# A change to a kernel

A Trainium2 kernel in raw Bass. Each change is traced through the code before it is run; then its result is given, and at the end why.

## The inputs

From the reference program:

~~~python
D_MODEL = 1024
BATCH = 1
SEQ = 256
DEPTH = 2
D_MIX = D_MODEL
CONV_W = D_MIX // 4
CONV_K = 31
POOL_W = D_MIX // 4
POOL_WINDOWS = (2, 4, 8, 16)
POOL_G = 4
POOL_GW = POOL_W // POOL_G
HEAD_DIM = 64
ATTN_W = D_MIX // 2
N_HEADS = ATTN_W // HEAD_DIM
IDX_HEADS = 4
IDX_DIM = 64
TOPK_MAX = 256
Q_BLOCK = 128
ROPE_THETA = 10000.0
PLE_DIM = 256
EPS = 1e-6
SPLITS = (CONV_W, CONV_W, CONV_W,
          POOL_W, POOL_W,
          ATTN_W, ATTN_W, ATTN_W, ATTN_W,
          IDX_HEADS * IDX_DIM, IDX_DIM, IDX_HEADS)
D_IN = 3 * CONV_W + 2 * POOL_W + 4 * ATTN_W + IDX_HEADS * IDX_DIM + IDX_DIM + IDX_HEADS
CTX_LEN = 256
GRID_W = 64
NEG_INF = -1e30
GLA_HEADS = 6
GLA_DK = 32
GLA_DV = 64
GLA_LOWRANK = 16
GLA_TAU = 16.0
GLA_CHUNK = 16
ROPE_BASE = 10000.0
SC_WIDTH = 256
SC_GROUPS = 4
NA_HEADS = 6
NA_DH = 64
NA_WIN_ROWS = 8
NA_WIN_COLS = 16
FFN_DIM = 2816
GLA_QK = GLA_HEADS * GLA_DK
GLA_V = GLA_HEADS * GLA_DV
NA_W = NA_HEADS * NA_DH
_drawn_inputs = setup_inputs
def setup_inputs(seed=0):
    out = dict(first_inputs(seed))
    for name, value in second_inputs(seed + 1).items():
        if name != "x":
            out[name + "_2"] = value
    return out
def setup_inputs(seed=0):
    import zlib
    import numpy as np
    out = dict(_drawn_inputs(seed))
    spreads = {}
    factors = {'conv_dw_b': 4.73,
     'conv_ln_b': 8.0,
     'conv_pw_b': 5.814,
     'pool_b': 6.271,
     'gla_wg2_fw_2': 2.916,
     'gla_bg_fw_2': 8.0,
     'gla_wg2_bw_2': 2.872,
     'gla_bg_bw_2': 8.0,
     'gla_norm_g_2': 6.386,
     'sc_conv_b_2': 8.0,
     'na_rpb_2': 64.0,
     'ffn_conv_b_2': 7.119,
     'norm_ffn_g_2': 2.962}
    for name, (base, spread) in spreads.items():
        noise = np.random.default_rng([zlib.crc32(name.encode()), seed]).standard_normal(out[name].shape)
        drawn = base * np.exp(spread * noise) if base else spread * noise
        out[name] = __import__('jax').numpy.asarray(drawn.astype(out[name].dtype))
    for name, factor in factors.items():
        out[name] = (out[name] * factor).astype(out[name].dtype)
    return out
~~~

## The kernel

This version passes the check below. Parts that the changes do not touch are left out, as marked.

~~~python
from contextlib import ExitStack
import numpy as np
import concourse.bass as bass
from concourse import mybir
F32 = mybir.dt.float32
F32R = mybir.dt.float32r
ALU = mybir.AluOpType
ACT = mybir.ActivationFunctionType
AX_X = mybir.AxisListType.X
P = 128
T = 256
TC = 512
TT = T // P
D = 1024
KS = D // P
DEPTH = 2
# ... lines 17 to 30 left out
FFN = 2816
FT = FFN // P
# ... lines 33 to 40 left out
VW = 384
def param_columns():
    cols, at = {}, 0
    def add(name, n):
# ... lines 45 to 62 left out
def unit_widths():
    w, plain = [], []
    def add(widths):
# ... lines 66 to 101 left out
def build(nc, ws, prm, cc, c1, c2, xt, ptin, mat1, bv1, wgp, nab, out):
    with ExitStack() as ctx:
        sems = {}
        def S(name):
            if name not in sems:
                sems[name] = ctx.enter_context(nc.semaphore(name))
            return sems[name]
        def sb(stack, name, shape, dt=F32):
            return stack.enter_context(nc.sbuf_tensor(name, shape, dt))
        X = sb(ctx, "X", [P, KS, TC])
        NHI = sb(ctx, "NHI", [P, KS, TC], F32R)
        NLO = sb(ctx, "NLO", [P, KS, TC], F32R)
# ... lines 114 to 118 left out
        MOD = sb(ctx, "MOD", [P, DEPTH, 48, 2])
        GM = sb(ctx, "GM", [P, KS, 2])
        CV2 = sb(ctx, "CV2", [P, KS, 2])
        ROWS = sb(ctx, "ROWS", [2, 512])
        def cst(name):
            a, n = CC[name]
            return CST[:, a:a + n]
# ... lines 126 to 128 left out
        st = ExitStack()
# ... lines 130 to 155 left out
        SG = sb(st, "SG", [P, 2, T])
        Y1 = sb(st, "Y1", [P, KS, T])
        MS1 = sb(st, "MS1", [P, 4, T])
# ... lines 159 to 163 left out
        st = ExitStack()
# ... lines 165 to 176 left out
        OM = sb(st, "OM", [P, 4, TC])
        st.close()
        st = ExitStack()
# ... lines 180 to 187 left out
        st = ExitStack()
        SQ2 = sb(st, "SQ2", [P, KS, TC])
        TB2 = sb(st, "TB2", [P, KS, TC])
        MS2 = sb(st, "MS2", [P, 4, TC])
        st.close()
        st = ExitStack()
# ... lines 194 to 199 stand in the diff
            a, n = C1[name]
            return K1[:, a:a + n]
# ... lines 202 to 204 left out
        def bc(ap, n):
            return ap.unsqueeze(1).broadcast_to([ap.shape[0], n, ap.shape[1]])
        def bl(ap, n):
            return ap.unsqueeze(2).broadcast_to([ap.shape[0], ap.shape[1], n])
        def half(h):
            return slice(64 * (h % 2), 64 * (h % 2) + 64)
# ... lines 211 to 216 left out
        class Side:
            def __init__(self, eng, name):
                self.eng, self.name, self.seen, self.u, self.tile = eng, name, {}, 0, 0
            def nth(self, name, k=1):
                self.seen[name] = self.seen.get(name, 0) + k
                return self.seen[name]
            def next_tile(self):
                self.tile += 1
                return (self.tile - 1) % 4
# ... lines 226 to 231 left out
        SH1, SC1, G1, SH2, SC2, G2 = (KS * i for i in range(6))
        block = ctx.enter_context(nc.Block())
        @block.sync
        def _(sp):
# ... lines 236 to 243 left out
            sp.wait_ge(S("x_new"), KS * (DEPTH + 2))
            sp.dma_start(out, X[:, :, 0:T]).then_inc(S("stored"), 16)
            sp.wait_ge(S("stored"), 16)
        @block.gpsimd
        def _(pool):
# ... lines 249 to 262 left out
            pool.wait_ge(S("y_split"), me.nth("y_split", KS * DEPTH))
            for l in range(DEPTH):
                pool.wait_ge(S("x_split"), me.nth("x_split", KS))
# ... lines 266 to 275 left out
                pool.wait_ge(S("y_split"), me.nth("y_split", 5))
# ... lines 277 to 282 left out
                pool.wait_ge(S("y_split"), me.nth("y_split", 3))
                pool.wait_ge(S("x_split"), me.nth("x_split", KS))
        @block.tensor
        def _(pe):
            me = Side(pe, "pe")
            held, made = {}, {}
            def read_by(b, freed):
                made[freed] = made.get(freed, 0) + 1
                held[b] = (S(freed), made[freed])
            def unit():
                u = me.u
                me.u += 1
                k = SPLIT_NO[u]
                pe.wait_ge(S("lo_ready"), k + 1)
                return WHI[:, k % SPL, :], WLO[:, k % SPL, :]
# ... lines 298 to 309 left out
            def columns(b):
                pe.wait_ge(S("rows_copied"), me.nth("rows_copied"))
                for j in range(4):
                    ins = nc.tensor.matmul(bank[b][:, 2 * j:2 * j + 2], ROWS[:, j * P:(j + 1) * P], cst("ident")[0:2, 0:2],
# ... lines 314 to 320 stand in the diff
                o = bank[b][:, 0:n]
# ... lines 322 to 327 stand in the diff
                    nc.tensor.matmul(o, hi[:, w], xl, start=False, stop=False)
                    ins = nc.tensor.matmul(o, lo[:, w], xh, start=False, stop=(s == slabs - 1))
                    if s % 8 == 7 and s != slabs - 1:
# ... lines 331 to 337 stand in the diff
                for u in range(4):
# ... lines 339 to 344 stand in the diff
                            nc.tensor.matmul(o, xh, hi[:, c], start=(s == 0), stop=False)
                            nc.tensor.matmul(o, xl, hi[:, c], start=False, stop=False)
                            ins = nc.tensor.matmul(o, xh, lo[:, c], start=False, stop=(s == 7))
                    ins.then_inc(S("unit_done"), 1)
                for b in range(tts):
                    read_by(b, "v_freed")
            def x_lat(s):
# ... lines 352 to 366 stand in the diff
                    if i < n:
                        if i % 2 in held:
                            pe.wait_ge(*held[i % 2])
                        score(items[i], bank[i % 2]).then_inc(S("s_ready"), 1)
                        read_by(i % 2, "s_freed")
                    if between is not None:
# ... lines 373 to 383 left out
                    if i >= 3:
# ... lines 385 to 392 left out
                        if ends_pair(it, uc):
                            ins.then_inc(S("pv_done"), 1)
                            read_by(b, "o_freed")
                        else:
                            ins.then_inc(S("pv_done"), 1)
# ... lines 398 to 412 stand in the diff
                    if b in held:
                        pe.wait_ge(*held[b])
# ... lines 415 to 417 left out
                    read_by(b, "rot_freed")
# ... lines 419 to 476 left out
                for src, given, freed in ((CV, "conv_ready", "xc_ready"), (CT, "conv_sq", "cvar_eps")):
                    pe.wait_ge(S(given), me.nth(given))
# ... lines 479 to 497 left out
                pe.wait_ge(S("y_split"), me.nth("y_split", KS))
# ... lines 499 to 501 left out
                for u in range(2):
                    hi, lo = unit()
                    for j in range(4):
                        b = me.next_tile()
                        if b in held:
                            pe.wait_ge(*held[b])
                        for k in range(2):
                            w = slice((2 * j + k) * P, (2 * j + k + 1) * P)
                            nc.tensor.matmul(bank[b][:, 0:T], hi[:, w], PLEH[:, 0, k, :], start=(k == 0), stop=False)
                            nc.tensor.matmul(bank[b][:, 0:T], hi[:, w], PLEH[:, 1, k, :], start=False, stop=False)
                            ins = nc.tensor.matmul(bank[b][:, 0:T], lo[:, w], PLEH[:, 0, k, :], start=False, stop=(k == 1))
# ... lines 513 to 537 stand in the diff
                    lat = name in LAT_ONLY and not uc
                    fm(KS, T if lat else TC, x_lat if lat else x_all, "z_freed")
                pe.wait_ge(S("ld_c2"), 16 * 2 * (l + 1))
                pe.wait_ge(S("z_freed"), me.nth("z_freed", NZ2))
                for t in range(3):
# ... lines 543 to 546 left out
                    read_by(t % 2, "rot_freed")
# ... lines 548 to 658 left out
                def pv2(j, it, bk):
                    h, qt, nk, own = it
                    o, k0 = (T, 2) if own else (0, 0)
                    for kt in range(nk // P):
                        ins = nc.tensor.matmul(bk[half(h), o + qt * P:o + (qt + 1) * P],
                                               V2[:, k0 + kt, VW + h * 64:VW + (h + 1) * 64],
# ... lines 665 to 687 stand in the diff
            split = 0
            def A(out, in_, func=ACT.Copy, **kw):
                return nc.scalar.activation(out, in_, func, **kw)
# ... lines 691 to 702 left out
            def rest(n=1):
                for _ in range(n):
                    me.u += 1
                    split_to(me.u + AHEAD)
            def plain(n):
                me.u += n
            def ahead():
                split_to(me.u + AHEAD)
# ... lines 711 to 716 stand in the diff
                    act.wait_ge(S("cols_ready"), me.nth("cols_ready"))
# ... lines 718 to 730 stand in the diff
                    A(NHI[:, s, o:o + n], src[:, s, 0:n]).then_inc(S("xh_ready"), 1)
            def softmax(items, lbuf, pbuf, ptbuf, stb, scale, done, between=None):
                n = len(items)
                for i in range(n + 2):
                    if i < n:
                        k, nk = i % 3, items[i][2]
                        act.wait_ge(S("l_ready"), me.nth("l_ready"))
                        A(pbuf[:, k, 0:nk], lbuf[:, k, 0:nk], ACT.Exp, bias=stb[:, k, 1:2], scale=scale,
                          accum_out=stb[:, k, 2:3]).then_inc(S("e_ready"), 1)
                    if between is not None:
# ... lines 741 to 751 left out
            act.dma_start(X[:, :, 0:T], xt[:, :, 0:T]).then_inc(S("ld_x"), 16)
            act.wait_ge(S("ld_prm"), 16)
# ... lines 754 to 760 stand in the diff
                ahead()
                split_hi(T, Y1, 0, "t_ready")
                copy_rows(6, first_u)
                rest(4)
                for t in range(NZ1):
                    unit()
                    A(Z[:, t, :], bank[me.next_tile()][:, 0:T], ACT.Identity, bias=prm_col(f"bin{l}", t)).then_inc(S("z_freed"), 1)
                    if t == 12:
                        for qt in range(TT):
                            act.wait_ge(S("wi_ready"), me.nth("wi_ready"))
                            A(WI[:, qt, :], bank[6 + qt][:, 0:IDXH]).then_inc(S("wi_freed"), 1)
                    if 15 <= t < 19:
                        for i in (2 * (t - 15), 2 * (t - 15) + 1):
# ... lines 774 to 777 left out
                            A(RL[:, i % 2, 0:nk], bank[6 + i % 2][:, 0:nk], ACT.Relu, scale=HD ** -0.5).then_inc(S("idx_freed"), 1)
                    if t == 19:
                        act.wait_ge(S("rl_used"), me.nth("rl_used", 2))
                        act.wait_ge(S("z_freed"), me.nth("z_freed", 20))
                        A(SG[:], Z[:, Z1["glu"]:Z1["glu"] + 2, :], ACT.Sigmoid).then_inc(S("glu_ready"), 1)
# ... lines 783 to 794 left out
                for m in range(2):
                    act.wait_ge(S("pw_ready"), me.nth("pw_ready"))
                    A(Y1[:, 2 + m, :], bank[2 + m][:, 0:T], ACT.Identity, bias=PB[:, m:m + 1],
# ... lines 798 to 807 stand in the diff
                    ins = A(CV[:, k, :], CV[:, k, :], ACT.Silu, bias=prm_col(f"lnb{l}", k), scale=prm_col(f"lng{l}", k))
                ins.then_inc(S("conv_silu"), 1)
                plain(3 * ROW_U)
                copy_rows(6, me.u)
                for m in range(2):
                    act.wait_ge(S("pw_ready"), me.nth("pw_ready"))
                    A(Y1[:, m, :], bank[m][:, 0:T], ACT.Identity, bias=prm_col(f"pwb{l}", m)).then_inc(S("pw_freed"), 1)
                ahead()
                split_hi(T, Y1, 0, "y_ready", range(2))
                act.wait_ge(S("ld_p1"), 16 * 3 * (l + 1))
                A(PLEH[:, 0, :, :], PIN[:]).then_inc(S("ple_hi"), 1)
                rest(KS)
                me.tile += KS
                split_hi(T, X, T, "wo_freed")
                for u in range(2):
                    for j in range(4):
                        if j == 3:
                            unit()
                        else:
                            act.wait_ge(S("ple_ready"), me.nth("ple_ready"))
                        A(Y1[:, 4 * u + j, :], bank[me.next_tile()][:, 0:T]).then_inc(S("ple_freed"), 1)
# ... lines 829 to 841 stand in the diff
            act.wait_ge(S("x_split"), me.nth("x_split", KS * DEPTH))
            act.wait_ge(S("y_split"), me.nth("y_split", KS * DEPTH))
            act.wait_ge(S("pw_freed"), me.nth("pw_freed", 4 * DEPTH))
            for l in range(DEPTH):
                uc = l < DEPTH - 1
# ... lines 847 to 859 stand in the diff
                for v in range(2):
                    unit(4)
                    for t in range(4):
                        A(V2[:, t, v * VW:(v + 1) * VW], bank[t][:, 0:VW]).then_inc(S("v_freed"), 1)
                for i, name in enumerate(TILES2):
                    unit()
                    w = T if name in LAT_ONLY and not uc else TC
                    z, g = ZB[:, i, 0:w], bank[me.next_tile()][:, 0:w]
                    if name == "glr":
                        ins = A(z, g, ACT.Identity, bias=cst("glrone"))
# ... lines 870 to 874 left out
                for i in range(4):
                    act.wait_ge(S("gate_ready"), me.nth("gate_ready"))
                    g = gate_part(GTA, i)
                    A(g, bank[2 + i % 2][:, 0:VW].rearrange("p (t k) -> p t k", t=2), ACT.Abs).then_inc(S("act_chain"), 1)
                    act.wait_ge(S("act_chain"), me.nth("act_chain"))
                    A(g, g, ACT.Exp, scale=-1.0).then_inc(S("act_chain"), 1)
                    act.wait_ge(S("act_chain"), me.nth("act_chain"))
                    A(g, g, ACT.Ln, bias=1.0).then_inc(S("gln_ready"), 1)
# ... lines 883 to 885 left out
                for h in range(GH):
# ... lines 887 to 891 left out
                    for w in range(2):
                        act.wait_ge(S("kq_ready"), me.nth("kq_ready"))
                        A(KQ[:, w, :], bank[w][:], scale=1.0 if w == 0 else GDK ** -0.5).then_inc(S("kq_freed"), 1)
                    for d in range(2):
# ... lines 896 to 898 left out
                        A(E0[r, T:TC], EY[r, d, T:TC], ACT.Exp, scale=-1.0, bias=BM[r, d, 4:5]).then_inc(S("e0_ready"), 1)
                        act.wait_ge(S("e0_ready"), me.nth("e0_ready"))
                        act.wait_ge(S("ex_ready"), me.nth("ex_ready"))
                        A(EY[:, d, :], EX[:], ACT.Exp).then_inc(S("ey_ready"), 1)
# ... lines 903 to 910 left out
                    A(A0[:].rearrange("p a t -> p (a t)"), bank[1][:]).then_inc(S("ax_freed"), 1)
# ... lines 912 to 921 stand in the diff
                act.wait_ge(S("dec_ready"), me.nth("dec_ready", 2))
                for k in range(2):
                    act.wait_ge(S("yo_ready"), me.nth("yo_ready"))
                    A(NHI[:, 3 + k, 0:n], ZB[:, Z2["scx"] + k, 0:n]).then_inc(S("xh_ready"), 1)
                act.wait_ge(S("y_split"), me.nth("y_split", 5))
                def done2(it):
                    if ends_pair(it, uc):
# ... lines 929 to 931 left out
                        A(NHI[:, 5 + k, 0:n], OY[:, k, 0:n]).then_inc(S("xh_ready"), 1)
                if l == 0:
                    act.wait_ge(S("o_freed"), me.nth("o_freed", 4 * DEPTH))
# ... lines 935 to 950 stand in the diff
                for p in range(FT + 2):
                    if p < FT:
                        for w in range(2):
                            unit()
                            j = w * FT + p
                            if w == 0 and p >= 3:
                                act.wait_ge(S("hid_split"), me.nth("hid_split"))
                            A(CF[:, w, p % 3, 0:n], bank[me.next_tile()][:, 0:n], ACT.Identity,
                              bias=prm_col(f"fb{l}", j), scale=prm_col(f"fw{l}", 2 * FT + j)).then_inc(S("centre_ready"), 1)
                    if 1 <= p < FT + 1:
                        act.wait_ge(S("up_freed"), me.nth("up_freed", 2))
                        A(CF[:, 0, (p - 1) % 3, 0:n], CF[:, 0, (p - 1) % 3, 0:n], ACT.Silu).then_inc(S("fsilu_ready"), 1)
                    if p >= 2:
# ... lines 964 to 973 stand in the diff
            V = nc.vector
            split = 0
            def split_to(n):
                nonlocal split
                while split < min(n, NU):
# ... lines 979 to 984 left out
                    V.tensor_tensor(WLO[:, k % SPL, 0:w], RAWB[:, u % RAW, 0:w], WHI[:, k % SPL, 0:w].bitcast(F32),
                                    ALU.subtract).then_inc(S("lo_ready"), 1)
            def rest(n=1):
                for _ in range(n):
                    me.u += 1
                    split_to(me.u + AHEAD)
# ... lines 991 to 994 left out
            def unit(n=1):
# ... lines 996 to 1013 stand in the diff
                    dve.wait_ge(S("xh_ready"), me.nth("xh_ready"))
                    V.tensor_tensor(NLO[:, s, o:o + n], src[:, s, 0:n], NHI[:, s, o:o + n].bitcast(F32), ALU.subtract).then_inc(S(done), 1)
            def modulation(b):
# ... lines 1017 to 1019 left out
                V.tensor_tensor(MOD[:, l, first:first + 4, :], bank[b][:, 0:8].rearrange("p (j c) -> p j c", c=2),
                                bl(prm_col(f"bada{l}", first, 4), 2), ALU.add).then_inc(S("mod_done"), 1)
            taken = [0]
            def softmax(items, bias, lbuf, pbuf, stb, scale, between=None):
                n = len(items)
                for i in range(n + 1):
                    if i < n:
# ... lines 1027 to 1037 left out
                        V.tensor_scalar(stb[:, k, 1:2], stb[:, k, 0:1], -scale, None, ALU.mult).then_inc(S("l_ready"), 1)
# ... lines 1039 to 1053 left out
            for l in range(DEPTH):
                dve.wait_ge(S("ld_p1"), 16 * 3 * (l + 1))
                stats(T, MS1)
                for s in range(KS):
                    V.scalar_tensor_tensor(Y1[:, s, :], X[:, s, 0:T], prm_col(f"norm{l}", s), MS1[:, 3, :],
                                           ALU.mult, ALU.mult).then_inc(S("t_ready"), 1)
# ... lines 1060 to 1094 left out
                        V.tensor_tensor(sc, sc, causal, ALU.add).then_inc(S("dve_chain"), 1)
# ... lines 1096 to 1102 left out
                        V.tensor_scalar(MB[:, qt, 0:nk], sc, -2.0e38, -1.0e30, ALU.is_gt, ALU.mult).then_inc(S("dve_chain"), 1)
                        dve.wait_ge(S("dve_chain"), me.nth("dve_chain"))
                        V.tensor_tensor(MB[:, qt, 0:nk], MB[:, qt, 0:nk], causal, ALU.add).then_inc(S("dve_chain"), 1)
                        dve.wait_ge(S("dve_chain"), me.nth("dve_chain"))
                for t in range(NZ1):
# ... lines 1108 to 1131 left out
                    if t == 24:
                        dve.wait_ge(S("glu_ready"), me.nth("glu_ready"))
                        dve.wait_ge(S("z_freed"), me.nth("z_freed", 8))
                        V.tensor_tensor(UP[:, :, CONV_K - 1:], Z[:, Z1["val"]:Z1["val"] + 2, :], SG[:], ALU.mult).then_inc(S("dve_chain"), 1)
# ... lines 1136 to 1139 left out
                for j in range(4):
                    s = PP[:] if j == 0 else PS[:, j - 1, :, :]
                    V.tensor_tensor(PS[:, j, :, 16:], s[:, :, 16:], s[:, :, 16 - (1 << j):16 + T - (1 << j)], ALU.add).then_inc(S("dve_chain"), 1)
# ... lines 1143 to 1146 left out
                V.tensor_tensor(PB[:], prm_col(f"poolb{l}", 0, 2), prm_col(f"pools{l}", 0, 2), ALU.mult).then_inc(S("dve_chain"), 1)
                dve.wait_ge(S("dve_chain"), me.nth("dve_chain"))
                V.tensor_tensor(PD[:], PD[:], PP[:, :, 16:], ALU.subtract).then_inc(S("pool_ready"), 1)
# ... lines 1150 to 1168 left out
                V.tensor_tensor(CV[:], CV[:], bc(bank[4][:, 0:T], 2), ALU.subtract).then_inc(S("xc_ready"), 1)
# ... lines 1170 to 1173 left out
                for m in range(2, KS):
                    V.tensor_tensor(Y1[:, m, :], Y1[:, m, :] if m < 4 else OB[:, m - 4, :], GT1[:, m, :], ALU.mult).then_inc(S("y_ready"), 1)
# ... lines 1176 to 1182 stand in the diff
                for m in range(2):
                    dve.wait_ge(S("pw_freed"), me.nth("pw_freed"))
                    V.tensor_tensor(Y1[:, m, :], Y1[:, m, :], GT1[:, m, :], ALU.mult).then_inc(S("y_ready"), 1)
                ahead()
                split_lo(T, Y1, 0, "y_split", range(2))
                modulation(6)
                dve.wait_ge(S("ple_hi"), me.nth("ple_hi"))
                V.tensor_tensor(PLEH[:, 1, :, :], PIN[:], PLEH[:, 0, :, :].bitcast(F32), ALU.subtract).then_inc(S("ple_split"), 1)
                for m in range(KS):
                    unit()
                    V.tensor_tensor(X[:, m, 0:T], X[:, m, 0:T], bank[me.next_tile()][:, 0:T], ALU.add).then_inc(S("wo_freed"), 1)
# ... lines 1194 to 1199 left out
                for m in range(KS):
                    rest()
                    dve.wait_ge(S("gate_freed"), me.nth("gate_freed"))
                    V.tensor_tensor(Y1[:, m, :], Y1[:, m, :], SG[:, m % 2, :], ALU.mult).then_inc(S("dve_chain"), 1)
                    dve.wait_ge(S("dve_chain"), me.nth("dve_chain"))
                    V.tensor_tensor(X[:, m, 0:T], X[:, m, 0:T], Y1[:, m, :], ALU.add).then_inc(S("x_new"), 1)
                    if m == 0:
                        modulation(5)
            stats(T, MS1)
            for s in range(KS):
                V.scalar_tensor_tensor(X[:, s, 0:T], X[:, s, 0:T], prm_col("fin1", s), MS1[:, 3, :],
                                       ALU.mult, ALU.mult).then_inc(S("x_new"), 1)
            plain(ROW_U)
            def modulate(l, n, gain, shift, scale):
                V.scalar_tensor_tensor(GM[:], MOD[:, l, scale:scale + KS, :], 1.0, bl(prm_col(gain, 0, KS), 2),
# ... lines 1215 to 1231 stand in the diff
                    b = bank[me.next_tile()]
                    for c in range(n // T):
                        w = slice(c * T, (c + 1) * T)
                        ins = V.scalar_tensor_tensor(X[:, m, w], b[:, w], MOD[:, l, gate + m, c:c + 1], X[:, m, w],
                                                     ALU.mult, ALU.add)
                    ins.then_inc(S("wo_freed"), 1)
            def seq(ap, n):
                return ap.rearrange("p (s t) -> p s t", t=T)
            dve.wait_ge(S("x_new"), me.nth("x_new", KS * (DEPTH + 1)))
            dve.wait_ge(S("s_freed"), me.nth("s_freed", 0))
            for l in range(DEPTH):
# ... lines 1243 to 1269 left out
                for i in range(4):
                    dve.wait_ge(S("gln_ready"), me.nth("gln_ready"))
                    V.scalar_tensor_tensor(gate_part(GT, i), bank[2 + i % 2][:, 0:VW].rearrange("p (t k) -> p t k", t=2),
                                           0.0, gate_part(GTA, i), ALU.min, ALU.subtract).then_inc(S("g_ready"), 1)
                if uc:
                    plain(ROW_U)
                for h in range(GH):
                    def middles(d):
# ... lines 1278 to 1286 left out
                        V.tensor_tensor(AM[:].rearrange("p (i t) -> p i t", t=P),
                                        b.rearrange("p (i t) -> p i t", t=P),
                                        bl(BM[:, d, 0:4], P), ALU.subtract).then_inc(S("dve_chain"), 1)
                        dve.wait_ge(S("dve_chain"), me.nth("dve_chain"))
                    def exponents(d):
# ... lines 1292 to 1296 left out
                        V.tensor_tensor(EX[:, 1024:].rearrange("p (s t) -> p s t", t=P),
                                        bl(BM[:, d, 1 - d:4:2], P),
                                        EY[:, d, 0:TC].rearrange("p (s i t) -> p s i t", i=2, t=P)[:, :, d, :],
                                        ALU.subtract).then_inc(S("ex_ready"), 1)
# ... lines 1301 to 1323 left out
                    for s in range(2 if uc else 1):
# ... lines 1325 to 1328 left out
                        V.tensor_tensor(o, AM[:, 0:T].rearrange("p (a t) -> p a t", t=P),
                                        AM[:, T:].rearrange("p (a t) -> p a t", t=P), ALU.add).then_inc(S("af_ready"), 1)
# ... lines 1331 to 1333 left out
                        modulation(6 + (h // 2 + 1) % 2)
                    if h % 2 == 1:
# ... lines 1336 to 1342 stand in the diff
                        dve.wait_ge(S("rsilu_ready"), me.nth("rsilu_ready"))
                        V.scalar_tensor_tensor(OG[:, 0:n], OG[:, 0:n], prm_col(f"glag{l}"), OM[:, 2, 0:n],
                                               ALU.mult, ALU.mult).then_inc(S("yo_ready"), 1)
                        dve.wait_ge(S("yo_ready"), me.nth("yo_ready"))
                        dve.wait_ge(S("xh_ready"), me.nth("xh_ready"))
                        V.tensor_tensor(NLO[:, k, 0:n], OG[:, 0:n], NHI[:, k, 0:n].bitcast(F32), ALU.subtract).then_inc(S("y_split"), 1)
                dve.wait_ge(S("gpv_done"), me.nth("gpv_done"))
                cc_, xx = ZB[:, Z2["scc"]:Z2["scc"] + 2, 0:n], ZB[:, Z2["scx"]:Z2["scx"] + 2, 0:n]
                V.tensor_tensor(cc_, cc_, xx, ALU.mult).then_inc(S("dve_chain"), 1)
                dve.wait_ge(S("dve_chain"), me.nth("dve_chain"))
                for k in range(2):
                    a, x = ZB[:, Z2["scc"] + k, 0:n], ZB[:, Z2["scx"] + k, 0:n]
                    w = [prm_col(f"scw{l}", 2 * tap + k) for tap in range(3)]
                    V.tensor_scalar(x, a, w[1], prm_col(f"scbias{l}", k), ALU.mult, ALU.add).then_inc(S("dve_chain"), 1)
                    dve.wait_ge(S("dve_chain"), me.nth("dve_chain"))
                    a, y = seq(a, n), seq(x, n)
                    V.scalar_tensor_tensor(y[:, :, 1:], a[:, :, :-1], w[0], y[:, :, 1:], ALU.mult, ALU.add).then_inc(S("dve_chain"), 1)
                    dve.wait_ge(S("dve_chain"), me.nth("dve_chain"))
                    V.scalar_tensor_tensor(y[:, :, :-1], a[:, :, 1:], w[2], y[:, :, :-1], ALU.mult, ALU.add).then_inc(S("dve_chain"), 1)
# ... lines 1362 to 1364 left out
                for k in range(2):
                    dve.wait_ge(S("xh_ready"), me.nth("xh_ready"))
                    V.tensor_tensor(NLO[:, 3 + k, 0:n], ZB[:, Z2["scx"] + k, 0:n], NHI[:, 3 + k, 0:n].bitcast(F32),
                                    ALU.subtract).then_inc(S("y_split"), 1)
# ... lines 1369 to 1382 left out
                for k in range(3):
                    dve.wait_ge(S("xh_ready"), me.nth("xh_ready"))
                    V.tensor_tensor(NLO[:, 5 + k, 0:n], OY[:, k, 0:n], NHI[:, 5 + k, 0:n].bitcast(F32),
                                    ALU.subtract).then_inc(S("y_split"), 1)
                ahead()
                residual(l, n, G1, 1)
                dve.wait_ge(S("wo_freed"), me.nth("wo_freed", KS))
# ... lines 1390 to 1522 left out
def kernel(**inp):
# ... lines 1524 to 1605 left out
    def slabs(x):
# ... lines 1607 to 1619 left out
~~~

## The check

Each version is built for the chip and then run in the instruction-level simulator with its race detector on. The run must end, and the outputs must be finite and agree with the reference within bounds. A version can fail by a data race, a semaphore race, a deadlock, NaN or inf, wrong values, a read of memory that it has not written, or a refusal by the build. The simulator fills memory that was never written with NaN and refuses most reads of bytes that still belong to an earlier tile.

## Change 1, to the kernel above

~~~diff
--- before.py
+++ after.py
@@ -194,6 +194,7 @@
         HHI = sb(st, "HHI", [P, FT, TC], F32R)
         HLO = sb(st, "HLO", [P, FT, TC], F32R)
         CF = sb(st, "CF", [P, 2, 3, TC])
+        SQF = sb(st, "SQF", [P, 4, TC])
         st.close()
         bank = [ctx.enter_context(nc.psum_tensor(f"bank{i}", [P, 512], F32)) for i in range(8)]
         def c1v(name):
@@ -314,7 +315,7 @@
                                            start=True, stop=True)
                 ins.then_inc(S("cols_ready"), 1)
                 read_by(b, "mod_done")
-            def fm(slabs, n, rhs, freed):
+            def fm(slabs, n, rhs, freed, given=None):
                 b = me.next_tile()
                 if b in held:
                     pe.wait_ge(*held[b])
@@ -322,6 +323,8 @@
                 for s in range(slabs):
                     if s % 8 == 0:
                         hi, lo = unit()
+                    if given is not None:
+                        pe.wait_ge(S(given), me.nth(given))
                     w = slice((s % 8) * P, (s % 8 + 1) * P)
                     xh, xl = rhs(s)
                     nc.tensor.matmul(o, hi[:, w], xh, start=(s == 0), stop=False)
@@ -331,7 +334,7 @@
                         ins.then_inc(S("unit_done"), 1)
                 ins.then_inc(S("unit_done"), 1)
                 read_by(b, freed)
-            def tm(tts, w):
+            def tm(tts, w, given=None):
                 for b in range(tts):
                     if b in held:
                         pe.wait_ge(*held[b])
@@ -339,6 +342,8 @@
                     hi, lo = unit()
                     for k in range(2):
                         s, c = 2 * u + k, slice(k * w, (k + 1) * w)
+                        if given is not None:
+                            pe.wait_ge(S(given), me.nth(given))
                         for t in range(tts):
                             o = bank[t][:, 0:w]
                             xh, xl = NHI[:, s, t * P:(t + 1) * P], NLO[:, s, t * P:(t + 1) * P]
@@ -352,15 +357,23 @@
                 return NHI[:, s, 0:T], NLO[:, s, 0:T]
             def x_all(s):
                 return NHI[:, s, :], NLO[:, s, :]
-            def stats(n, sq):
-                if 4 in held:
+            def stats(n, sq, p0=0, p1=KS // 2):
+                if p0 == 0 and 4 in held:
                     pe.wait_ge(*held[4])
-                for s in range(KS):
-                    if s % 2 == 0:
-                        pe.wait_ge(S("sq_ready"), me.nth("sq_ready"))
-                    ins = nc.tensor.matmul(bank[4][:, 0:n], cst("ones"), sq[:, s, 0:n], start=(s == 0), stop=(s == KS - 1))
-                ins.then_inc(S("ms_ready"), 1)
-                read_by(4, "ms_eps")
+                for p in range(p0, p1):
+                    pe.wait_ge(S("sq_ready"), me.nth("sq_ready"))
+                    for s in (2 * p, 2 * p + 1):
+                        ins = nc.tensor.matmul(bank[4][:, 0:n], cst("ones"), sq[:, s % sq.shape[1], 0:n], start=(s == 0), stop=(s == KS - 1))
+                    if p < KS // 2 - 1:
+                        ins.then_inc(S("sq_used"), 1)
+                    else:
+                        ins.then_inc(S("ms_ready"), 1)
+                        read_by(4, "ms_eps")
+            def stats_behind(m, n, sq):
+                if m in (5, 7):
+                    stats(n, sq, (m - 5) // 2, (m - 3) // 2)
+                if m == 7:
+                    stats(n, sq, 2)
             def attention(items, score, p, out, uc=False, between=None):
                 n = len(items)
                 for i in range(n + 3):
@@ -398,15 +411,12 @@
             pe.wait_ge(S("ld_cst"), 16)
             pe.wait_ge(S("c_ready"), me.nth("c_ready"))
             for l in range(DEPTH):
-                if l > 0:
-                    stats(T, Y1)
                 rows(5)
                 rows(6)
                 if l == 0:
                     stats(T, Y1)
                 columns(5)
-                pe.wait_ge(S("x_split"), me.nth("x_split", KS))
-                tm(TT, 512)
+                tm(TT, 512, "x_split")
                 columns(6)
                 def rotate(g):
                     k, b = 2 if g < 5 else 1, 4 + g % 2
@@ -513,25 +523,23 @@
                         ins.then_inc(S("unit_done" if j == 3 else "ple_ready"), 1)
                         read_by(b, "ple_freed")
                 rows(5)
-                pe.wait_ge(S("h_split"), me.nth("h_split", KS))
                 for m in range(KS):
-                    fm(KS, T, lambda s: (NHI[:, s, T:TC], NLO[:, s, T:TC]), "gate_freed")
+                    fm(KS, T, lambda s: (NHI[:, s, T:TC], NLO[:, s, T:TC]), "gate_freed", "h_split" if m == 0 else None)
                     if m == 0:
                         columns(5)
-            stats(T, Y1)
+                    stats_behind(m, T, Y1)
             rows(5)
             for l in range(DEPTH):
                 uc = l < DEPTH - 1
                 n, rhs = (TC, x_all) if uc else (T, x_lat)
-                stats(TC, SQ2)
                 if l == 0:
+                    stats(TC, SQ2)
                     columns(5)
                     rows(6)
                     rows(7)
                     columns(6)
-                pe.wait_ge(S("x_split"), me.nth("x_split", KS))
                 for v in range(2):
-                    tm(4, VW)
+                    tm(4, VW, "x_split" if v == 0 else None)
                     if l == 0 and v == 0:
                         columns(7)
                 for name in TILES2:
@@ -665,23 +673,20 @@
                                                PT2[:, j % 2, kt * P:(kt + 1) * P], start=(kt == 0), stop=(kt == nk // P - 1))
                     return ins
                 attention(items2(uc), score2, P2, pv2, uc)
-                pe.wait_ge(S("y_split"), me.nth("y_split", KS))
                 for m in range(KS):
-                    fm(KS, n, rhs, "wo_freed")
-                stats(n, SQ2)
+                    fm(KS, n, rhs, "wo_freed", "y_split" if m == 0 else None)
+                    stats_behind(m, n, SQ2)
                 if uc:
                     rows(5)
                     rows(6)
                     columns(5)
-                pe.wait_ge(S("x_split"), me.nth("x_split", KS))
                 for m in range(2 * FT):
-                    fm(KS, n, rhs, "up_freed")
+                    fm(KS, n, rhs, "up_freed", "x_split" if m == 0 else None)
                     if uc and m == 1:
                         columns(6)
-                pe.wait_ge(S("hid_split"), me.nth("hid_split", FT))
                 for m in range(KS):
-                    fm(FT, n, lambda s: (HHI[:, s, 0:n], HLO[:, s, 0:n]), "wo_freed")
-            stats(T, SQ2)
+                    fm(FT, n, lambda s: (HHI[:, s, 0:n], HLO[:, s, 0:n]), "wo_freed", "hid_split" if m == 0 else None)
+                    stats_behind(m, n, SQF)
         @block.scalar
         def _(act):
             me = Side(act, "act")
@@ -711,6 +716,13 @@
             def unit(n=1):
                 rest(n)
                 act.wait_ge(S("unit_done"), me.u)
+            def shift_hi(l, n, shift):
+                for s in range(KS):
+                    act.wait_ge(S("t_ready"), me.nth("t_ready"))
+                    for c in range(n // T):
+                        w = slice(c * T, (c + 1) * T)
+                        ins = A(NHI[:, s, w], TB2[:, s, w], ACT.Identity, bias=MOD[:, l, shift + s, c:c + 1])
+                    ins.then_inc(S("xh_ready"), 1)
             def copy_rows(b, u):
                 act.wait_ge(S("unit_done"), u)
                 if made_rows[0] > 0:
@@ -718,13 +730,22 @@
                 made_rows[0] += 1
                 A(ROWS[:], bank[b][0:2, :]).then_inc(S("rows_copied"), 1)
             made_rows = [0]
-            def stats(n, ms, sq):
+            def squares(n, sq, s, k):
+                A(sq[:, k:k + 2, 0:n], X[:, s:s + 2, 0:n], ACT.Square).then_inc(S("sq_ready"), 1)
+            def stats(n, sq):
                 for s in range(0, KS, 2):
-                    A(sq[:, s:s + 2, 0:n], X[:, s:s + 2, 0:n], ACT.Square).then_inc(S("sq_ready"), 1)
-                act.wait_ge(S("ms_eps"), me.nth("ms_eps"))
-                A(ms[:, 1, 0:n], ms[:, 0, 0:n], ACT.Ln).then_inc(S("act_chain"), 1)
-                act.wait_ge(S("act_chain"), me.nth("act_chain"))
-                A(ms[:, 2, 0:n], ms[:, 1, 0:n], ACT.Exp, scale=-0.5).then_inc(S("rs_guess"), 1)
+                    squares(n, sq, s, s)
+            def residual(n, units, sq):
+                ring = sq.shape[1]
+                for m in range(KS + 2):
+                    if m < KS:
+                        rest(units)
+                    if m >= 3 and m % 2 == 1:
+                        act.wait_ge(S("wo_freed"), me.nth("wo_freed", 2))
+                        if m - 3 >= ring:
+                            act.wait_ge(S("sq_used"), me.nth("sq_used"))
+                        squares(n, sq, m - 3, (m - 3) % ring)
+                me.tile += KS
             def split_hi(n, src, o, given, slabs=range(KS)):
                 for s in slabs:
                     act.wait_ge(S(given), me.nth(given))
@@ -754,7 +775,8 @@
             A(CV2[:], prm_col("cvec", 0, 2 * KS).rearrange("p (s c) -> p s c", c=2), ACT.Silu).then_inc(S("c_ready"), 1)
             act.wait_ge(S("ld_x"), 16)
             for l in range(DEPTH):
-                stats(T, MS1, Y1)
+                if l == 0:
+                    stats(T, Y1)
                 plain(2 * ROW_U)
                 first_u = me.u
                 copy_rows(5, first_u - ROW_U)
@@ -798,10 +820,6 @@
                       scale=prm_col(f"pools{l}", m)).then_inc(S("pw_freed"), 1)
                 act.wait_ge(S("xc_ready"), me.nth("xc_ready"))
                 A(CT[:], CV[:], ACT.Square).then_inc(S("conv_sq"), 1)
-                act.wait_ge(S("cvar_eps"), me.nth("cvar_eps"))
-                A(MS1[:, 1, :], MS1[:, 0, :], ACT.Ln).then_inc(S("act_chain"), 1)
-                act.wait_ge(S("act_chain"), me.nth("act_chain"))
-                A(MS1[:, 2, :], MS1[:, 1, :], ACT.Exp, scale=-0.5).then_inc(S("rs_guess"), 1)
                 split_hi(T, Y1, 0, "y_ready", range(2, KS))
                 act.wait_ge(S("cn_ready"), me.nth("cn_ready"))
                 for k in range(2):
@@ -829,13 +847,15 @@
                 plain(ROW_U)
                 copy_rows(5, me.u)
                 ahead()
-                for m in range(KS):
-                    unit()
+                for m in range(KS + 2):
+                    if m < KS:
+                        unit()
                     if m >= 2:
                         act.wait_ge(S("x_new"), me.nth("x_new"))
-                    A(SG[:, m % 2, :], bank[me.next_tile()][:, 0:T], ACT.Sigmoid).then_inc(S("gate_freed"), 1)
-                act.wait_ge(S("x_new"), me.nth("x_new", 2))
-            stats(T, MS1, Y1)
+                    if m < KS:
+                        A(SG[:, m % 2, :], bank[me.next_tile()][:, 0:T], ACT.Sigmoid).then_inc(S("gate_freed"), 1)
+                    if m >= 3 and m % 2 == 1:
+                        squares(T, Y1, m - 3, m - 3)
             plain(ROW_U)
             copy_rows(5, me.u)
             act.wait_ge(S("x_new"), me.nth("x_new", KS))
@@ -847,13 +867,14 @@
                 n = TC if uc else T
                 if l == 0:
                     act.wait_ge(S("ld_ctx"), 16)
-                stats(TC, MS2, SQ2)
+                if l == 0:
+                    stats(TC, SQ2)
                 if uc:
                     plain(2 * ROW_U)
                     first_u = me.u
                     copy_rows(6, first_u - ROW_U)
                 ahead()
-                split_hi(TC, TB2, 0, "t_ready")
+                shift_hi(l, TC, SH1)
                 if uc:
                     copy_rows(7, first_u)
                 act.wait_ge(S("x_split"), me.nth("x_split", KS))
@@ -912,10 +933,6 @@
                     act.wait_ge(S("gpv_done"), me.nth("gpv_done"))
                     if h % 2 == 1:
                         A(OM[:, 0, 0:n], bank[6 + (h // 2) % 2][:, 0:n], ACT.Square).then_inc(S("osq_ready"), 1)
-                        act.wait_ge(S("oms_eps"), me.nth("oms_eps"))
-                        A(OM[:, 3, 0:n], OM[:, 1, 0:n], ACT.Ln).then_inc(S("act_chain"), 1)
-                        act.wait_ge(S("act_chain"), me.nth("act_chain"))
-                        A(OM[:, 3, 0:n], OM[:, 3, 0:n], ACT.Exp, scale=-0.5).then_inc(S("rs_guess"), 1)
                         A(OM[:, 2, 0:n], ZB[:, Z2["r"] + h // 2, 0:n], ACT.Silu).then_inc(S("rsilu_ready"), 1)
                         act.wait_ge(S("yo_ready"), me.nth("yo_ready"))
                         A(NHI[:, h // 2, 0:n], OG[:, 0:n]).then_inc(S("xh_ready"), 1)
@@ -935,16 +952,13 @@
                 softmax(items2(uc), L2, P2, PT2, ST2, 1.0, done2)
                 ahead()
                 act.wait_ge(S("y_split"), me.nth("y_split", 3))
-                rest(KS)
-                me.tile += KS
-                act.wait_ge(S("wo_freed"), me.nth("wo_freed", KS))
-                stats(n, MS2, SQ2)
+                residual(n, 1, SQ2)
                 if uc:
                     plain(2 * ROW_U)
                     first_u = me.u
                     copy_rows(5, first_u - ROW_U)
                 ahead()
-                split_hi(n, TB2, 0, "t_ready")
+                shift_hi(l, n, SH2)
                 if uc:
                     copy_rows(6, first_u)
                 act.wait_ge(S("x_split"), me.nth("x_split", KS))
@@ -964,10 +978,7 @@
                         act.wait_ge(S("hid_ready"), me.nth("hid_ready"))
                         A(HHI[:, p - 2, 0:n], CF[:, 1, (p - 2) % 3, 0:n]).then_inc(S("hh_ready"), 1)
                 act.wait_ge(S("hid_split"), me.nth("hid_split", 3))
-                rest(3 * KS)
-                me.tile += KS
-                act.wait_ge(S("wo_freed"), me.nth("wo_freed", KS))
-            stats(T, MS2, SQ2)
+                residual(n, 3, SQF)
         @block.vector
         def _(dve):
             me = Side(dve, "dve")
@@ -996,18 +1007,18 @@
                 rest(n)
                 dve.wait_ge(S("unit_done"), me.u)
             def rsqrt(m, g, t, out):
-                V.tensor_tensor(t, g, g, ALU.mult).then_inc(S("dve_chain"), 1)
+                V.tensor_scalar(g, m, -0.5, None, ALU.mult).then_inc(S("dve_chain"), 1)
                 dve.wait_ge(S("dve_chain"), me.nth("dve_chain"))
-                V.tensor_tensor(t, t, m, ALU.mult).then_inc(S("dve_chain"), 1)
+                V.scalar_tensor_tensor(t, m, -0.5, g, ALU.mult, ALU.mult).then_inc(S("dve_chain"), 1)
                 dve.wait_ge(S("dve_chain"), me.nth("dve_chain"))
-                V.tensor_scalar(t, t, -0.5, 1.5, ALU.mult, ALU.add).then_inc(S("dve_chain"), 1)
+                V.tensor_tensor(t, t, g, ALU.mult).then_inc(S("dve_chain"), 1)
                 dve.wait_ge(S("dve_chain"), me.nth("dve_chain"))
-                V.tensor_tensor(out, g, t, ALU.mult).then_inc(S("dve_chain"), 1)
+                V.scalar_tensor_tensor(out, t, 1.5, g, ALU.add, ALU.mult).then_inc(S("dve_chain"), 1)
                 dve.wait_ge(S("dve_chain"), me.nth("dve_chain"))
             def stats(n, ms):
                 dve.wait_ge(S("ms_ready"), me.nth("ms_ready"))
                 V.tensor_scalar(ms[:, 0, 0:n], bank[4][:, 0:n], EPS, None, ALU.add).then_inc(S("ms_eps"), 1)
-                dve.wait_ge(S("rs_guess"), me.nth("rs_guess"))
+                dve.wait_ge(S("ms_eps"), me.nth("ms_eps"))
                 rsqrt(ms[:, 0, 0:n], ms[:, 2, 0:n], ms[:, 1, 0:n], ms[:, 3, 0:n])
             def split_lo(n, src, o, done, slabs=range(KS)):
                 for s in slabs:
@@ -1176,7 +1187,7 @@
                 dve.wait_ge(S("cstat_ready"), me.nth("cstat_ready"))
                 V.tensor_scalar(MS1[:, 0, :], bank[4][:, 0:T], EPS, None, ALU.add).then_inc(S("cvar_eps"), 1)
                 modulation(5)
-                dve.wait_ge(S("rs_guess"), me.nth("rs_guess"))
+                dve.wait_ge(S("cvar_eps"), me.nth("cvar_eps"))
                 rsqrt(MS1[:, 0, :], MS1[:, 2, :], MS1[:, 1, :], MS1[:, 3, :])
                 V.tensor_tensor(CV[:], CV[:], bc(MS1[:, 3, :], 2), ALU.mult).then_inc(S("cn_ready"), 1)
                 split_lo(T, Y1, 0, "y_split", range(2, KS))
@@ -1215,17 +1226,21 @@
                                        ALU.add, ALU.mult).then_inc(S("dve_chain"), 1)
                 dve.wait_ge(S("dve_chain"), me.nth("dve_chain"))
                 ahead()
-                for s in range(KS):
+                for s in range(KS + 1):
                     for c in range(n // T):
                         w = slice(c * T, (c + 1) * T)
-                        ins = V.scalar_tensor_tensor(TB2[:, s, w], X[:, s, w], GM[:, s, c:c + 1], MS2[:, 3, w], ALU.mult, ALU.mult)
-                    ins.then_inc(S("dve_chain"), 1)
-                    dve.wait_ge(S("dve_chain"), me.nth("dve_chain"))
-                    for c in range(n // T):
-                        w = slice(c * T, (c + 1) * T)
-                        ins = V.tensor_scalar(TB2[:, s, w], TB2[:, s, w], MOD[:, l, shift + s, c:c + 1], None, ALU.add)
-                    ins.then_inc(S("t_ready"), 1)
-                split_lo(n, TB2, 0, "x_split")
+                        if s < KS:
+                            ins = V.scalar_tensor_tensor(TB2[:, s, w], X[:, s, w], GM[:, s, c:c + 1], MS2[:, 3, w], ALU.mult, ALU.mult)
+                    if s < KS:
+                        ins.then_inc(S("t_ready"), 1)
+                    if s >= 1:
+                        dve.wait_ge(S("xh_ready"), me.nth("xh_ready"))
+                        dve.wait_ge(S("t_ready"), me.nth("t_ready"))
+                        for c in range(n // T):
+                            w = slice(c * T, (c + 1) * T)
+                            ins = V.scalar_tensor_tensor(NLO[:, s - 1, w], TB2[:, s - 1, w], MOD[:, l, shift + s - 1, c:c + 1],
+                                                         NHI[:, s - 1, w].bitcast(F32), ALU.add, ALU.subtract)
+                        ins.then_inc(S("x_split"), 1)
             def residual(l, n, gate, units):
                 for m in range(KS):
                     unit(units)
@@ -1336,7 +1351,7 @@
                         k = h // 2
                         dve.wait_ge(S("oms_ready"), me.nth("oms_ready"))
                         V.tensor_scalar(OM[:, 1, 0:n], bank[5][:, 0:n], EPS, None, ALU.add).then_inc(S("oms_eps"), 1)
-                        dve.wait_ge(S("rs_guess"), me.nth("rs_guess"))
+                        dve.wait_ge(S("oms_eps"), me.nth("oms_eps"))
                         rsqrt(OM[:, 1, 0:n], OM[:, 3, 0:n], OM[:, 0, 0:n], OM[:, 3, 0:n])
                         V.tensor_tensor(OG[:, 0:n], bank[6 + k % 2][:, 0:n], OM[:, 3, 0:n], ALU.mult).then_inc(S("og_read"), 1)
                         dve.wait_ge(S("og_read"), me.nth("og_read"))
~~~

### Trace

1. The hunks, in order.
- SBUF: new `SQF` `[P, 4, TC]` fp32, 8 KiB per partition, placed after `CF`.
- PE `fm`, `tm`: optional `given`, waited once per slab instead of a block wait of KS (or FT).
- PE `stats`: takes a range of pairs, indexes `sq` modulo its ring, adds `sq_used`; new `stats_behind`; bank 4.
- PE layer loops: `stats` moves behind the gate, wo and down tiles; `x_split`, `h_split`, `y_split`, `hid_split` become per-slab waits.
- ACT: `shift_hi`, `squares` and `residual` are new; Ln/Exp and `rs_guess` go; the gate loop runs to KS + 2.
- DVE: `rsqrt` is rewritten; `rs_guess` waits become `ms_eps`, `cvar_eps`, `oms_eps`; `modulate` forms NLO straight from TB2 and MOD.

2. Space. `HHI` and `HLO` are 45,056 bytes each, `CF` 12,288, so that stack grows from 102,400 to 110,592 bytes. Other stacks are left out, so no total can be formed.

3. Per-slab waits. `fm(..., "y_split" if m == 0 else None)` waits eight times, for counts +1 to +8; later tiles read slabs already covered. For `FT` = 22, `hid_split` is waited 22 times in m = 0. `tm(TT, 512, "x_split")` runs u = 0..3 and k = 0..1, eight slabs. `tm(4, VW, "x_split" if v == 0 else None)` is also eight. Counts agree with the removed waits.

4. Can `stats_behind` deadlock? PE at m = 5 runs pair 0, needing ACT's `squares` at its m = 3, which waits for `wo_freed` of tiles 0 and 1. At m = 7 PE runs pair 1 (ACT m = 5, tiles 2 and 3), then pairs 2 and 3 (ACT m = 7 and 9). ACT calls `rest(units)` for tile 7 before the squares of pair 2, so the hi halves of fm 7 do not wait on pair 3. Of the fm tiles, each pair waits only for earlier ones. No cycle appears. Bank 4 is apart from the fm banks 0 to 3, because `next_tile` returns values modulo 4.

5. The gate loop. At ACT m = 3 two `x_new` have been waited (m = 2 and 3), so X and Y1 slabs 0 and 1 are finished before `squares(T, Y1, 0, 0)` overwrites Y1. The last trip m = 9 has waited eight. This closes on `act.wait_ge(S("x_new"), me.nth("x_new"))`.

6. The ring in `SQF`. `residual(n, 3, SQF)` has `ring` = 4. Trips: m = 3 writes slots 0,1 (slabs 0,1); m = 5 writes slots 2,3; m = 7 writes slots 0,1 again (slabs 4,5); m = 9 writes slots 2,3 again (slabs 6,7). The guard is `if m - 3 >= ring: act.wait_ge(S("sq_used"), me.nth("sq_used"))`. What values does it wait for? `nth` starts at zero in ACT's `Side`, and this is the only printed ACT wait for the newly added name; `SQ2` has ring 8 and never takes it. So the first down projection waits for 1 at m = 7 and 2 at m = 9.

7. What has PE added by then? `if p < KS // 2 - 1: ins.then_inc(S("sq_used"), 1)` is unconditional in the buffer, three per full statistic. Before the first `SQF` there are: `stats(T, Y1)` at l = 0 (3), two `stats_behind(m, T, Y1)` sets (6), `stats(TC, SQ2)` (3), and the first wo `stats_behind(m, n, SQ2)` (3). That is 15. Waits for 1 and 2 are already met, so they say nothing about the SQF reads. In layer 1 the waits are 3 and 4, staler still.

8. Does something else order m = 9? Its write to slots 2,3 must follow PE's pair 1, which reads `sq[:, 2]` and `sq[:, 3]`. PE issues pair 1 after fm 7. ACT's other wait there is the eighth `wo_freed`, which DVE gives after fm 7's `unit_done`. That increment sits on fm 7's last matmul, before the pair 1 matmuls. `rest` is called only for m < KS, so at m = 8 and 9 no weight-slot wait occurs; any wait on `unit_done` at m = 7 reaches at most fm 7, since later units need this very statistic. So PE's reads for pair 1 and ACT's Square write into the same slots are unordered. The Trainium skill's architecture page says the engines run in parallel and meet only through semaphores.

9. The same question for m = 7 against pair 0: `wo_freed` 6 covers fm 5, and pair 0 follows fm 5. The split lines with SPL and AHEAD are left out, so this one may be covered by a weight-slot wait. Step 8 does not depend on it.

10. `shift_hi` and `modulate`. DVE gives `t_ready` per slab, ACT writes NHI from TB2 plus shift, then DVE waits `xh_ready` and computes (TB2 + shift) - NHI. DVE's loop runs s = 0..8, so slab 7 is handled at s = 8; with s = 8 and c = 0 the first write is skipped. DVE also waits its own `t_ready`. The count is eight on both sides. The scalar pointers are `[P, 1]` fp32 columns, and both tensors start at partition 0. This closes.

11. `rsqrt`. Its first line is `V.tensor_scalar(g, m, -0.5, None, ALU.mult)`, so g = -0.5 m. Then t = (-0.5 m) g = 0.25 m², t = t g = -0.125 m³, out = (1.5 - 0.125 m³)(-0.5 m). For m = 1 this is -0.6875 in place of 1. The remaining lines are a Newton step and need g near m^-0.5, which the removed ACT Ln/Exp used to give. No other writer supplies it. Every normalisation is wrong, in sign too. The result stays finite for moderate m; growth through the residuals could go further, which the printed lines do not settle.

12. The new waits `ms_eps`, `cvar_eps` and `oms_eps` guard DVE's own write before `rsqrt` reads it. The increments are DVE's own, and each rsqrt stage waits `dve_chain`. In `OM`, slot 0 becomes t after `oms_ready`, when PE has read the square. No new race there.

13. Ranking. Two faults stand: the unordered reuse of `SQF` slots 2,3 in the first down projection, present on every schedule as a missing order, and the broken `rsqrt`, whose wrong values appear only when outputs are compared, unless overflow intervenes. The race detector acts during the run, so the data race is expected first, with wrong values the main alternative.

Verdict before the run: it fails with a data race (chance of passing: 2 in 100).

### Result

The version produced NaN or inf.

~~~text
NonfiniteError: MS2 has 1664 nonfinite elements, 2.5390625%
~~~

## Trying a fix

Step 11 found it: without a guess near m^-0.5, `rsqrt` cubes large mean squares, likely overflowing `MS2`, with 1664 nonfinite elements (2.5390625%). DVE must raise m to -0.5 itself. Steps 6 to 8 found the second fault: `sq_used` needs one increment per ring wait.

~~~diff
--- before.py
+++ after.py
@@ -365,7 +365,7 @@
                     for s in (2 * p, 2 * p + 1):
                         ins = nc.tensor.matmul(bank[4][:, 0:n], cst("ones"), sq[:, s % sq.shape[1], 0:n], start=(s == 0), stop=(s == KS - 1))
-                    if p < KS // 2 - 1:
+                    if p < (KS - sq.shape[1]) // 2:
                         ins.then_inc(S("sq_used"), 1)
-                    else:
+                    if p == KS // 2 - 1:
                         ins.then_inc(S("ms_ready"), 1)
                         read_by(4, "ms_eps")
@@ -1008,5 +1008,5 @@
                 dve.wait_ge(S("unit_done"), me.u)
             def rsqrt(m, g, t, out):
-                V.tensor_scalar(g, m, -0.5, None, ALU.mult).then_inc(S("dve_chain"), 1)
+                V.tensor_scalar(g, m, -0.5, None, ALU.pow).then_inc(S("dve_chain"), 1)
                 dve.wait_ge(S("dve_chain"), me.nth("dve_chain"))
                 V.scalar_tensor_tensor(t, m, -0.5, g, ALU.mult, ALU.mult).then_inc(S("dve_chain"), 1)
~~~

With `ALU.pow`, g is m^-0.5 and the three remaining lines are a Newton step with t = -0.5 m g². `sq_used` now rises only for pairs 0 and 1 of `SQF`, two per down projection against two ACT waits, so m = 7 and m = 9 follow the right reads without a cycle. Risks are the build's support of `ALU.pow`, its accuracy, and aliasing of `SQF` in left-out stacks. A pass is likely. Chance of passing: 85 in 100.

The patched version was refused by the build.

~~~text
DOES NOT COMPILE: (TensorScalarPtr: I-13350)Source Kernel "kernel:"File "kernel.py",line 1010 [INTERNAL_ERROR] [NCC_IXCG864] ISA check failed
 6# 0x0000563CD779059B in bin/walrus_driver
[cut]
~~~

### A second try, on top of the first

The first try's reading of `rsqrt` was not refuted, but its patch fell short: the build refuses it before any run, with NCC_IXCG864, "ISA check failed", at line 1010, for TensorScalarPtr. Counted from the hunk, line 1010 is the `ALU.pow` line, the only new operation. The message is cut after its stack frames. The remaining three lines are a correct Newton step, out = g (1.5 - 0.5 m g²), but g needs a value near m^-0.5 from operations that build. The earlier kernel obtained it with ACT's `Ln` and `Exp` at scale -0.5; removing those was the faulty part of the change. A repair returns that guess and `rs_guess` at each statistic, including the convolution and `OM` ones, and keeps the moved statistics, rings, per-slab waits and `shift_hi`.

~~~diff
--- before.py
+++ after.py
@@ -731,4 +731,9 @@
                 A(ROWS[:], bank[b][0:2, :]).then_inc(S("rows_copied"), 1)
             made_rows = [0]
+            def guess(given, m, t, g):
+                act.wait_ge(S(given), me.nth(given))
+                A(t, m, ACT.Ln).then_inc(S("act_chain"), 1)
+                act.wait_ge(S("act_chain"), me.nth("act_chain"))
+                A(g, t, ACT.Exp, scale=-0.5).then_inc(S("rs_guess"), 1)
             def squares(n, sq, s, k):
                 A(sq[:, k:k + 2, 0:n], X[:, s:s + 2, 0:n], ACT.Square).then_inc(S("sq_ready"), 1)
@@ -746,4 +751,5 @@
                             act.wait_ge(S("sq_used"), me.nth("sq_used"))
                         squares(n, sq, m - 3, (m - 3) % ring)
+                guess("ms_eps", MS2[:, 0, 0:n], MS2[:, 1, 0:n], MS2[:, 2, 0:n])
                 me.tile += KS
             def split_hi(n, src, o, given, slabs=range(KS)):
@@ -778,4 +784,5 @@
                 if l == 0:
                     stats(T, Y1)
+                    guess("ms_eps", MS1[:, 0, :], MS1[:, 1, :], MS1[:, 2, :])
                 plain(2 * ROW_U)
                 first_u = me.u
@@ -821,4 +828,5 @@
                 act.wait_ge(S("xc_ready"), me.nth("xc_ready"))
                 A(CT[:], CV[:], ACT.Square).then_inc(S("conv_sq"), 1)
+                guess("cvar_eps", MS1[:, 0, :], MS1[:, 1, :], MS1[:, 2, :])
                 split_hi(T, Y1, 0, "y_ready", range(2, KS))
                 act.wait_ge(S("cn_ready"), me.nth("cn_ready"))
@@ -857,4 +865,5 @@
                     if m >= 3 and m % 2 == 1:
                         squares(T, Y1, m - 3, m - 3)
+                guess("ms_eps", MS1[:, 0, :], MS1[:, 1, :], MS1[:, 2, :])
             plain(ROW_U)
             copy_rows(5, me.u)
@@ -870,4 +879,5 @@
                 if l == 0:
                     stats(TC, SQ2)
+                    guess("ms_eps", MS2[:, 0, :], MS2[:, 1, :], MS2[:, 2, :])
                 if uc:
                     plain(2 * ROW_U)
@@ -934,4 +944,5 @@
                     if h % 2 == 1:
                         A(OM[:, 0, 0:n], bank[6 + (h // 2) % 2][:, 0:n], ACT.Square).then_inc(S("osq_ready"), 1)
+                        guess("oms_eps", OM[:, 1, 0:n], OM[:, 3, 0:n], OM[:, 3, 0:n])
                         A(OM[:, 2, 0:n], ZB[:, Z2["r"] + h // 2, 0:n], ACT.Silu).then_inc(S("rsilu_ready"), 1)
                         act.wait_ge(S("yo_ready"), me.nth("yo_ready"))
@@ -1008,6 +1019,4 @@
                 dve.wait_ge(S("unit_done"), me.u)
             def rsqrt(m, g, t, out):
-                V.tensor_scalar(g, m, -0.5, None, ALU.pow).then_inc(S("dve_chain"), 1)
-                dve.wait_ge(S("dve_chain"), me.nth("dve_chain"))
                 V.scalar_tensor_tensor(t, m, -0.5, g, ALU.mult, ALU.mult).then_inc(S("dve_chain"), 1)
                 dve.wait_ge(S("dve_chain"), me.nth("dve_chain"))
@@ -1019,5 +1028,5 @@
                 dve.wait_ge(S("ms_ready"), me.nth("ms_ready"))
                 V.tensor_scalar(ms[:, 0, 0:n], bank[4][:, 0:n], EPS, None, ALU.add).then_inc(S("ms_eps"), 1)
-                dve.wait_ge(S("ms_eps"), me.nth("ms_eps"))
+                dve.wait_ge(S("rs_guess"), me.nth("rs_guess"))
                 rsqrt(ms[:, 0, 0:n], ms[:, 2, 0:n], ms[:, 1, 0:n], ms[:, 3, 0:n])
             def split_lo(n, src, o, done, slabs=range(KS)):
@@ -1188,5 +1197,5 @@
                 V.tensor_scalar(MS1[:, 0, :], bank[4][:, 0:T], EPS, None, ALU.add).then_inc(S("cvar_eps"), 1)
                 modulation(5)
-                dve.wait_ge(S("cvar_eps"), me.nth("cvar_eps"))
+                dve.wait_ge(S("rs_guess"), me.nth("rs_guess"))
                 rsqrt(MS1[:, 0, :], MS1[:, 2, :], MS1[:, 1, :], MS1[:, 3, :])
                 V.tensor_tensor(CV[:], CV[:], bc(MS1[:, 3, :], 2), ALU.mult).then_inc(S("cn_ready"), 1)
@@ -1352,5 +1361,5 @@
                         dve.wait_ge(S("oms_ready"), me.nth("oms_ready"))
                         V.tensor_scalar(OM[:, 1, 0:n], bank[5][:, 0:n], EPS, None, ALU.add).then_inc(S("oms_eps"), 1)
-                        dve.wait_ge(S("oms_eps"), me.nth("oms_eps"))
+                        dve.wait_ge(S("rs_guess"), me.nth("rs_guess"))
                         rsqrt(OM[:, 1, 0:n], OM[:, 3, 0:n], OM[:, 0, 0:n], OM[:, 3, 0:n])
                         V.tensor_tensor(OG[:, 0:n], bank[6 + k % 2][:, 0:n], OM[:, 3, 0:n], ALU.mult).then_inc(S("og_read"), 1)
~~~

Each DVE statistic again has one ACT guess: three for `MS1` norms, five for `MS2`, and one per convolution and `OM` pair. Each guess follows its squares and DVE's eps write, so no wait cycle appears, and only operations the earlier kernel built are used. The `sq_used` repair stays untested by the refused build. Left-out lines or an overlap of `SQF` could still show a race, but a pass is likely. Chance of passing: 87 in 100.

The patched version passed the check.

The pass confirms that the restored guess and the printed Newton lines suffice in the simulator; the patched version was not run on a chip. It cures the fault by computing m^-0.5 again. It gives up one part of the change: `Ln`, `Exp` and the `rs_guess` handoff return to ACT. No run tested the `sq_used` hunk alone, so it is not proven. The first cause's "cubes" fits t; out grows as m⁴/16. Its "DVE must raise m to -0.5 itself" is false: the passing patch takes the guess from ACT.

## Why change 1 failed

The rule comes from the code's arithmetic: a Newton step for the reciprocal square root needs g near m^-0.5. The output multiplies X in `modulate`, so large tokens grow instead of being normalised. ScalarE's `Ln` and `Exp` with scale -0.5 protected the original kernel. A chip would be harmed, since the code's formula is not a reciprocal square root.

The trace in hindsight. Step 11 left "growth through the residuals could go further, which the printed lines do not settle", and step 13 said that wrong values "appear only when outputs are compared, unless overflow intervenes" and ranked the race first. The overflow was not followed: the factor grows as m⁴/16 for large m, and the norm with `fin1` writes its product back into X, whose mean square feeds the first `rsqrt` on `MS2`. In fp32, out overflows above m of about 8.6e9. Step 11's "in sign too" is also false for m above about 2.29, where 0.125m³ exceeds 1.5 and out is positive. Order should have counted too: `stats(TC, SQ2)` and the wo statistic both use `MS2` before the first `SQF` reuse, and the stage-one norms already use the bad formula.

The stale `sq_used` wait of steps 6 to 8 stands by the code, but no run reported a race, and no version with that fault alone is shown. It does not explain the nonfinite values: it would only let pair 1 read the squares of slabs 6 and 7 in place of those of slabs 2 and 3, and the statistic sums the squares of slabs 6 and 7 in any case. The patched version lacks it: only pairs 0 and 1 of `SQF` increment, so two increments meet two waits in each down projection.

To carry over. When a change replaces the starting guess of a Newton reciprocal square root, work out the result's power of m, follow it through the chained norms to overflow, and rank by which norm runs before any later race.
